# A change to a kernel

A Trainium2 kernel in raw Bass. Each change is traced through the code before it is run; then its result is given, and at the end why.

## The inputs

From the reference program:

~~~python
D_MODEL = 1024
BATCH = 1
SEQ = 256
DEPTH = 2
N_MIXERS = 2
N_GLA_LAYERS = (DEPTH + 1) // 2
N_ATTN_LAYERS = DEPTH // 2
GRID_W = 64
GLA_HEADS = 4
GLA_KEY_DIM = D_MODEL // 2
GLA_VAL_DIM = D_MODEL
GLA_DK = GLA_KEY_DIM // GLA_HEADS
GLA_DV = GLA_VAL_DIM // GLA_HEADS
GLA_GATE_RANK = 16
GLA_GATE_NORMALIZER = 16.0
GLA_CHUNK = 64
GLA_IN_DIM = 2 * GLA_KEY_DIM + 2 * GLA_VAL_DIM + 2 * GLA_GATE_RANK
ATTN_HEAD_DIM = 128
ATTN_Q_HEADS = D_MODEL // ATTN_HEAD_DIM
ATTN_KV_HEADS = 2
ATTN_GROUP = ATTN_Q_HEADS // ATTN_KV_HEADS
ATTN_QKV_DIM = (ATTN_Q_HEADS + 2 * ATTN_KV_HEADS) * ATTN_HEAD_DIM
QUERY_BLOCK = 128
ROPE_THETA = 10000.0
ROPE_PAIRS_PER_AXIS = ATTN_HEAD_DIM // 4
D_FF = 2816
CONV_WIDTH = 3
NORM_EPS = 1e-6
DEPTH_2 = 1
D_CONV = 1024
CONV_WIDTH_2 = 31
RWKV_HEAD = 64
RWKV_HEADS = D_MODEL // RWKV_HEAD
D_RWKV = RWKV_HEADS * RWKV_HEAD
DECAY_LORA = 64
AAA_LORA = 64
TS_WIDTH = 3 * D_RWKV + DECAY_LORA + AAA_LORA
RMS_EPS = 1e-6
LN_EPS = 1e-5
def setup_inputs(seed=0):
    out = dict(first_inputs(seed))
    for name, value in second_inputs(seed + 1).items():
        if name != "x":
            out[name + "_2"] = value
    return out
def setup_inputs(seed=0):
    import zlib
    import numpy as np
    out = dict(_drawn_inputs(seed))
    spreads = {}
    factors = {'norm_mix': 4.296,
     'norm_ffn': 5.729,
     'gla_b_gate_f': 2.891,
     'gla_b_gate_b': 2.954,
     'gla_norm': 8.0,
     'attn_q_norm': 23.378,
     'attn_k_norm': 28.658,
     'ffn_b_conv': 5.969,
     'ada_b_2': 8.0,
     'norm_g_2': 3.24,
     'conv_b_2': 64.0,
     'conv_ln_g_2': 64.0,
     'conv_ln_b_2': 64.0,
     'rwkv_w2_2': 64.0,
     'rwkv_a0_2': 8.0,
     'rwkv_a2_2': 3.282,
     'rwkv_k_k_2': 64.0,
     'rwkv_k_a_2': 8.0,
     'rwkv_gn_g_2': 52.12,
     'rwkv_gn_b_2': 64.0}
    for name, (base, spread) in spreads.items():
        noise = np.random.default_rng([zlib.crc32(name.encode()), seed]).standard_normal(out[name].shape)
        drawn = base * np.exp(spread * noise) if base else spread * noise
        out[name] = __import__('jax').numpy.asarray(drawn.astype(out[name].dtype))
    for name, factor in factors.items():
        out[name] = (out[name] * factor).astype(out[name].dtype)
    return out
~~~

## The kernel

This version passes the check below. Parts that the changes do not touch are left out, as marked.

~~~python
from contextlib import ExitStack
import numpy as np
import concourse.bass as bass
from concourse import mybir
F32 = mybir.dt.float32
F32R = mybir.dt.float32r
I32 = mybir.dt.int32
ALU = mybir.AluOpType
ACT = mybir.ActivationFunctionType
AX_X = mybir.AxisListType.X
P = 128
D = 1024
T = 256
KT = D // P
FF = 2816
FI = FF // 256
CH = 64
NC = T // CH
GH_ = 4
QH, KVH = 8, 2
RING = 3
# ... lines 22 to 25 left out
DECAY = -float(np.exp(np.float32(-0.5)))
# ... lines 27 to 50 left out
LAST = [_item for _s in range(-3, 9) for _item in STEP_BLOCKS[_s]]
PLACE = {_item: N_L3 + _i for _i, _item in enumerate(LAST)}
NAME_AT = {_n: _item for _item, _n in PLACE.items()}
N_COUT, N_ROUT, N_OUT = (PLACE[_name, 0] for _name in ("cout", "rout", "out"))
N_END = N_L3 + len(LAST)
QKV_ORDER = (4, 5, 0, 1, 2, 3)
def bank_of(n):
    if N_GIN + 8 <= n < N_GOUT:
        return 1
    if N_AOUT <= n < N_F1:
        return 5 + (n - N_AOUT) % RING
    if N_ROUT <= n < N_ROUT + 2:
        return 4 + n - N_ROUT
    return n % RING if n < N_L3 else n % 2
# ... lines 65 to 82 left out
NCST = _at
def constants():
# ... lines 85 to 104 left out
    src = s % CH
# ... lines 106 to 119 left out
        self.eng, self.sem, self.n, self.turn = eng, sem, 0, None
# ... lines 121 to 137 left out
def program(nc, a, out):
    with ExitStack() as ctx:
# ... lines 140 to 142 left out
        def sem(name):
            if name not in sems:
                sems[name] = ctx.enter_context(nc.semaphore(name))
            return sems[name]
        X = sb("x", [P, KT, T])
        HF = sb("hf", [P, KT, T])
        xh_at = nc.sbuf_base + -nc.sbuf_base % 32
        XH, XL = sb("xh", [P, KT, T], F32R), sb("xl", [P, KT, T], F32R)
        XB = nc.alloc_sbuf_tensor_at("x_returned", [P, KT, T], F32, offset=xh_at)[:]
# ... lines 152 to 156 left out
        WH = sb("wh", [P, RING, KT, BW], F32R)
        WL = sb("wl", [P, RING, KT, BW], F32R)
# ... lines 159 to 171 left out
        C = sb("consts", [P, NCST])
        U = sb("u", [P, 2, 2, T + 2])
        RS = sb("rs", [P, T])
        small = sb("small", [P, 64])
        mod = sb("mod", [P, 32])
# ... lines 177 to 179 left out
        eps_rms, eps_ln, eps_gn, half_ln = (C[:, NCST - 4 + j:NCST - 3 + j] for j in range(4))
        PS = [ctx.enter_context(nc.psum_tensor(f"bank{i}", [P, 512], F32))[:] for i in range(4)]
# ... lines 182 to 186 left out
        def vec(name, j=0, n=1):
            return V[:, COL[name] + j:COL[name] + j + n]
        ident, ones, blk, rot = cst("ident"), cst("ones"), cst("blk"), cst("rot")
# ... lines 190 to 197 left out
        w_hi_ready, w_lo_ready, block_done = sem("w_hi_ready"), sem("w_lo_ready"), sem("block_done")
        evacuated = sem("evacuated")
        out_added = sem("out_added")
        consts_landed = sem("consts_landed")
        def split_hi(act, n, i=0):
            act.wait_ge(raw_landed[n % RING], 16 * (n // RING + 1) + 16 * i)
            if n >= RING:
                act.wait_ge(block_done, n - RING + 1 + RING * i)
            nc.scalar.activation(WH[:, n % RING, :, :], RAW[:, n % RING, :, :], ACT.Copy)\
                .then_inc(w_hi_ready, 1)
        def split_lo(eng, n, i=0):
            eng.wait_ge(w_hi_ready, n + 1 + RING * i)
            eng.tensor_tensor(WL[:, n % RING, :, :], RAW[:, n % RING, :, :],
                              WH[:, n % RING, :, :].bitcast(F32), ALU.subtract).then_inc(w_lo_ready, 1)
        def load(sp, n, src, i=0):
            if n >= RING:
                sp.wait_ge(w_lo_ready, n - RING + 1 + RING * i)
# ... lines 215 to 217 left out
            sp.dma_start(dst, src).then_inc(raw_landed[n % RING], 16)
        def split_hi_half(act, n, half):
            if half == 0:
                act.wait_ge(raw_landed[n % RING], 16 * (n // RING + 1))
                act.wait_ge(block_done, n - RING + 1)
# ... lines 223 to 226 left out
        def split_lo_half(dve, n, half):
# ... lines 228 to 232 left out
            if half:
                ins.then_inc(w_lo_ready, 1)
        def cols(w, c0):
            return w[:, c0:c0 + BW].rearrange("(k p) n -> p k n", p=P)
        def three(ps, wh, wl, xh, xl, start, stop, moving_weights=False):
            if moving_weights:
                nc.tensor.matmul(ps, xh, wh, start=start, stop=False)
                nc.tensor.matmul(ps, xh, wl, start=False, stop=False)
                return nc.tensor.matmul(ps, xl, wh, start=False, stop=stop)
            nc.tensor.matmul(ps, wh, xh, start=start, stop=False)
            nc.tensor.matmul(ps, wh, xl, start=False, stop=False)
            return nc.tensor.matmul(ps, wl, xh, start=False, stop=stop)
        def product(pe, n, bank, xh, xl, i=0, moving_weights=False, ready=None, between_halves=None):
            pe.wait_ge(w_lo_ready, n + 1 + RING * i)
            s = n % RING
            for m in range(2):
                ps = PS[bank][:, m * T:(m + 1) * T]
# ... lines 250 to 261 left out
            last.then_inc(block_done, 1)
# ... lines 263 to 276 left out
        def _(sp):
            sp.dma_start(X[:, :, :], a["x"]).then_inc(sem("x_landed"), 16)
            sp.dma_start(C[:, :], a["consts"]).then_inc(consts_landed, 16)
            sp.dma_start(V[:, :], a["vecs"]).then_inc(consts_landed, 16)
# ... lines 281 to 283 left out
            sp.dma_start(w_up[:, 0, :], a["gla_w_gate_up_f"]).then_inc(sem("rank_landed"), 16)
            sp.dma_start(w_up[:, 1, :], a["gla_w_gate_up_b"]).then_inc(sem("rank_landed"), 16)
# ... lines 286 to 290 left out
            def mlp(layer, n0):
                up, down = a["ffn_w_up"][layer], a["ffn_w_down"][layer]
                down_b = down.rearrange("(i k p) n -> i p k n", k=2, p=P)
                load(sp, n0, cols(up, 0))
                load(sp, n0 + 1, cols(up, FF))
                with sp.Fori(0, FI - 1) as i:
                    def upc(first):
                        return up[:, bass.ds(i * BW + (first + BW), BW)].rearrange("(k p) n -> p k n", p=P)
                    load(sp, n0 + 2, upc(0), i)
                    load(sp, n0 + 3, upc(FF), i)
                    load(sp, n0 + 4, down[bass.ds(i * BW, BW), :].rearrange("(k p) (c n) -> p k c n", p=P, n=BW), i)
                load(sp, n0 + 3 * FI - 1, down[(FI - 1) * BW:FF, :].rearrange("(k p) (c n) -> p k c n", p=P, n=BW))
            mlp(0, N_F0)
            for j, part in enumerate(QKV_ORDER):
                load(sp, N_QKV + j, cols(a["attn_w_qkv"], part * BW))
            columns(a["attn_w_out"], N_AOUT, 0, 4)
            mlp(1, N_F1)
            sp.wait_ge(sem("attn_split"), QH)
            sp.dma_start(w_lora, w_in[:, 6 * D:6 * D + P].rearrange("(k p) n -> p k n", p=P))\
                .then_inc(sem("lora_landed"), 16)
            sp.dma_start(w2a2[0:64, :], a["rwkv_w2_2"]).then_inc(sem("lora_landed"), 16)
            sp.dma_start(w2a2[64:128, :], a["rwkv_a2_2"]).then_inc(sem("lora_landed"), 16)
            sources = {"val": (w_in, 0), "gate": (w_in, D), "og": (w_in, 2 * D), "r": (w_in, 3 * D),
                       "k": (w_in, 4 * D), "v": (w_in, 5 * D), "rog": (w_in, 6 * D + P),
                       "gc": (w_in, 7 * D + P), "gr": (w_in, 8 * D + P), "cout": (a["w_conv_out_2"], 0),
                       "rout": (a["w_rwkv_out_2"], 0), "out": (a["w_out_2"], 0)}
            for n in range(N_L3, N_END):
                name, j = NAME_AT[n]
                w, c0 = sources[name]
                load(sp, n, cols(w, c0 + j * BW))
                if (name, j) == ("val", 0):
                    sp.wait_ge(sem("normed"), 20)
                    sp.dma_start(a["x_aside"], X[:, :, :]).then_inc(sem("x_aside_stored"), 16)
                if (name, j) == ("cout", 3):
# ... lines 325 to 333 stand in the diff
        LA = tiles(24, 8)
        QD, KI, KE = tiles(32, 8), tiles(40, 8), tiles(48, 8)
        TMP8 = tiles(56, 8)
        OT = tiles(56, 8)
        SF = [tiles(24, 3), tiles(0, 3)]
        SBK = [tiles(27, 3), flat(3, 3).rearrange("p (a t) -> p a t", a=3)]
        KET = [flat(30, 2), flat(6, 2)]
        ATT = sb("att", [P, 2, P])
        ATTS = [ATT, HF[:, 6, :].rearrange("p (a t) -> p a t", a=2)]
        GSQ = [HF[:, 2 * h:2 * h + 2, :] for h in range(3)] + [tiles(44, 2)]
# ... lines 344 to 355 left out
        QK_AT = (8, 0, 2, 4, 6)
# ... lines 357 to 376 left out
        ST, RHS = ATT[:, 0, 0:64], ATT[:, 1, 0:64]
        GNS = w_r[:, :, :].rearrange("p k n -> p (k n)")
        LORA = RS
        HEADS = (slice(0, 64), slice(64, 128))
        ACROSS = ((HEADS[0], HEADS[1]), (HEADS[1], HEADS[0]))
        YM = X
        GC = V_
        U31 = flat(55, 9)[:, 0:KT * (T + 30)].rearrange("p (k t) -> p k t", k=KT)
        S8 = tiles(55, 8)
        CONV = HF
        GT = sb("gate_tiles", [P, 2, 2, T])
        TAPS = 31 * KT
        ada_ring = [flat(40 + 12 * h, 12) for h in range(2)]
        ada_rows = [flat(40 + 2 * h, 2) for h in range(2)]
        sc_col = small[:, 0:8]
        ada_v = a["ada_w_2"].rearrange("(k p) n -> p k n", p=P)
        @block.gpsimd
        def _(pool):
            pool.wait_ge(sem("rms_split"), 4)
            pool.wait_ge(sem("gla_out_split"), 2)
            for k in range(KT):
                if k >= 2:
                    pool.wait_ge(sem("ada_summed"), k - 1)
                pool.dma_start(ada_ring[k % 2], ada_v[:, k, :]).then_inc(sem(f"ada_landed{k % 2}"), 16)
# ... lines 401 to 405 left out
        def put_blocks(s, names, last=24):
# ... lines 407 to 418 left out
        for q, item in enumerate((("hi", N_ROUT + 2, 0), ("hi", N_ROUT + 2, 1), ("lo", N_ROUT + 2, 0),
                                  ("lo", N_ROUT + 2, 1))):
# ... lines 421 to 433 left out
        def _(pe):
            def sums(i):
                for g in range(4):
                    pe.wait_ge(sem("squares_ready"), 4 * i + g + 1)
                    for k in (2 * g, 2 * g + 1):
                        last = nc.tensor.matmul(PS[3][:, 0:T], ones, HF[:, k, :], start=k == 0, stop=k == KT - 1)
                last.then_inc(sem("square_sums"), 1)
            def early_product(i, n, bank):
                eh, el = EARLY[i]
                pe.wait_ge(w_lo_ready, n + 1)
                s = n % RING
                for m in range(2):
                    for k in range(KT):
# ... lines 447 to 450 left out
                        if m == 0 and k % 2:
                            pe.wait_ge(sem("squares_ready"), 4 * i + k // 2 + 1)
                            for kk in (k - 1, k):
                                summed = nc.tensor.matmul(PS[3][:, 0:T], ones, HF[:, kk, :], start=kk == 0,
                                                          stop=kk == KT - 1)
                            if k == KT - 1:
                                summed.then_inc(sem("square_sums"), 1)
                last.then_inc(block_done, 1)
            def out_projection(n0, a0, xh, xl, ready=None):
                for j in range(4):
                    if j >= RING:
                        pe.wait_ge(out_added, a0 + j - RING + 1)
                    product(pe, n0 + j, bank_of(n0 + j), xh, xl, ready=None if j else ready)
            def mlp(layer, n0, e0):
# ... lines 465 to 473 left out
                def down(n, s, i=0, first=False, last=False):
                    pe.wait_ge(w_lo_ready, n + 1 + RING * i)
                    pe.wait_ge(sem("hidden_split"), g0 + s + 1 + i)
                    wh = WH[:, n % RING, :, :].rearrange("p (k c) n -> p k (c n)", k=2)
                    wl = WL[:, n % RING, :, :].rearrange("p (k c) n -> p k (c n)", k=2)
                    for k in range(2):
                        for m in range(KT):
                            ps = PS[4 + m // 2][:, (m % 2) * T:(m % 2 + 1) * T]
# ... lines 482 to 484 left out
                            nc.tensor.matmul(ps, wh[:, k, ms], GH[:, k, :], start=start, stop=False,
                                             skip_group_check=True)
                            nc.tensor.matmul(ps, wh[:, k, ms], GL[:, k, :], start=False, stop=False,
                                             skip_group_check=True)
                            ins = nc.tensor.matmul(ps, wl[:, k, ms], GH[:, k, :], start=False, stop=stop,
                                                   skip_group_check=True)
                            if stop and m in (1, 3, 5):
                                ins.then_inc(sem("down_summed"), 1)
                    ins.then_inc(block_done, 1)
                if layer == 0:
                    pe.wait_ge(out_added, 3)
# ... lines 496 to 510 left out
            def ada(k):
                pe.wait_ge(sem(f"ada_landed{k % 2}"), 16 * (k // 2 + 1))
                if k == 0:
                    pe.wait_ge(sem("silu_c_ready"), 1)
                    pe.wait_ge(sem("rstd_ready"), 2)
# ... lines 516 to 595 left out
            def gla_gate(j, m):
                n = N_GIN + 8 + j
                if m == 0:
                    pe.wait_ge(w_lo_ready, n + 1)
# ... lines 600 to 604 left out
                if m:
                    last.then_inc(block_done, 1)
# ... lines 607 to 647 left out
            for j in range(6):
# ... lines 649 to 653 left out
                elif j == 1:
                    pe.wait_ge(sem("rstd_ready"), 3)
# ... lines 656 to 688 left out
            def out_part(j, half):
                n = N_AOUT + j
                if half == 0:
                    pe.wait_ge(w_lo_ready, n + 1)
                    if j == RING:
                        pe.wait_ge(out_added, 5)
                for k in range(4 * half, 4 * half + 4):
                    for m in range(2):
                        ps = PS[bank_of(n)][:, m * T:(m + 1) * T]
                        wh, wl = (w[:, n % RING, k, m * P:(m + 1) * P] for w in (WH, WL))
                        if j == 0 or half == 0:
                            pe.wait_ge(sem("attn_split"), k + 1)
                        nc.tensor.matmul(ps, wh, GH[:, k, :], start=k == 0 and m == 0, stop=False,
                                         skip_group_check=True)
                        nc.tensor.matmul(ps, wh, GL[:, k, :], start=False, stop=False, skip_group_check=True)
                        last = nc.tensor.matmul(ps, wl, GH[:, k, :], start=False, stop=k == KT - 1,
                                                skip_group_check=True)
                if half:
                    last.then_inc(block_done, 1)
# ... lines 708 to 740 left out
            def lora():
                pe.wait_ge(sem("lora_landed"), 48)
                for k in range(KT):
                    last = nc.tensor.matmul(PS[3][:, 0:T], w_lora[:, k, :], HF[:, k, :], start=k == 0, stop=k == KT - 1)
                last.then_inc(sem("lora_rows"), 1)
            def bank_freed(n):
                if n < N_L3 + 2:
                    return
                if N_ROUT <= n < N_ROUT + 2:
                    pe.wait_ge(sem("inverse_ready"), 8)
                    return
                m = max(k for k in range(N_L3, n) if bank_of(k) == bank_of(n))
                if m < N_COUT:
                    pe.wait_ge(evacuated, taken(m))
                elif m < N_ROUT:
                    pe.wait_ge(sem("cout_used"), m - N_COUT + 1)
                elif m < N_OUT:
                    pe.wait_ge(sem("rout_used"), m - N_ROUT + 1)
                else:
                    pe.wait_ge(out_added, 8 + m - N_OUT + 1)
            def operands(n, m, k):
                s, ms = n % RING, slice(m * P, (m + 1) * P)
                hi, lo = {"cout": (CYH, CYL), "rout": (YH, XL), "out": (GH, GL)}.get(NAME_AT[n][0], (XH, XL))
                return (PS[bank_of(n)][:, m * T:(m + 1) * T], WH[:, s, k, ms], WL[:, s, k, ms], hi[:, k, :],
                        lo[:, k, :])
            def unit(n, u):
                if u == 0:
                    pe.wait_ge(w_lo_ready, n + 1)
                    bank_freed(n)
                m = u // 4
                for k in (2 * (u % 4), 2 * (u % 4) + 1):
                    if n == N_L3 and m == 0 and k % 2 == 0:
# ... lines 773 to 780 stand in the diff
            def rout_part(j, k):
                n = N_ROUT + j
                if k == 0:
                    pe.wait_ge(w_lo_ready, n + 1)
                    bank_freed(n)
                pe.wait_ge(sem("rwkv_split"), k + 1)
                for m in range(2):
                    ps, wh, wl, xh, xl = operands(n, m, k)
                    nc.tensor.matmul(ps, wh, xh, start=k == 0 and m == 0, stop=False, skip_group_check=True)
                    nc.tensor.matmul(ps, wh, xl, start=False, stop=False, skip_group_check=True)
                    last = nc.tensor.matmul(ps, wl, xh, start=False, stop=k == KT - 1, skip_group_check=True)
                if k == KT - 1:
                    last.then_inc(block_done, 1)
            def whole(n):
                for u in range(8):
                    unit(n, u)
            def ln(step):
                if step == 0:
                    pe.wait_ge(sem("conv_done"), 1)
                    pe.wait_ge(sem("gn_rstd"), 5)
                    for g in range(KT):
                        last = nc.tensor.matmul(PS[2][:, 0:T], ones, CONV[:, g, :], start=g == 0, stop=g == KT - 1)
                    last.then_inc(sem("ln_sums"), 1)
                if step == 3:
                    pe.wait_ge(sem("ln_squares"), 1)
                    for g in range(KT):
                        last = nc.tensor.matmul(PS[2][:, 0:T], ones, S8[:, g, :], start=g == 0, stop=g == KT - 1)
# ... lines 808 to 850 left out
            def middle(p, r):
                sc = SC[p % 2]
                if r == 0:
# ... lines 854 to 857 left out
                    for x, name in enumerate(("scores_b", "scores_k")):
                        for c in range(NC):
                            for rows in HEADS:
                                ps = PS[4 + x][rows, :].rearrange("p (y c t) -> p y c t", y=2, c=NC)
# ... lines 862 to 864 left out
                elif r == 1:
# ... lines 866 to 878 left out
                    for rows, other in ACROSS:
                        nc.tensor.matmul(PS[4][other, 0:T], ident[rows, rows], XT0[rows, :], start=True, stop=False,
                                         skip_group_check=True)
# ... lines 882 to 916 left out
            def chain(p, r):
# ... lines 918 to 920 left out
                if hop == 0:
# ... lines 922 to 937 left out
                    if c:
                        for rows in HEADS:
                            nc.tensor.matmul(PS[7][rows, oc], ST[rows, :], kr[rows, 1, c, :], start=False, stop=False,
                                             skip_group_check=True)
# ... lines 942 to 949 left out
                else:
# ... lines 951 to 955 left out
                    if c < NC - 1:
                        for x in range(2):
                            for rows in HEADS:
                                last = nc.tensor.matmul(PS[3][rows, 128:192], TK[p % 2][rows, c, x, :],
                                                        uv[x][rows, c, :], start=x == 0, stop=x == 1,
                                                        skip_group_check=True)
                        last.then_inc(sem("update_summed"), 1)
                    for x in range(2):
                        for rows in HEADS:
                            last = nc.tensor.matmul(PS[7][rows, oc], uv[x][rows, c, :], sc[x][rows, 1, c, :],
                                                    start=c == 0 and x == 0, stop=x == 1, skip_group_check=True)
# ... lines 967 to 969 left out
            whole(N_L3)
            lora()
            whole(N_L3 + 1)
            whole(N_L3 + 2)
            for s in range(-2, 9):
                for r in range(12):
                    if r == 2 and 0 <= s + 1 < 8:
                        turn_v(s + 1)
                    if 0 <= s < 8:
                        chain(s, r)
                    if 0 <= s + 1 < 8:
                        middle(s + 1, r)
                    slot(s, r)
                    if s + 2 < 8:
# ... lines 984 to 994 stand in the diff
            def ck(ap):
                return ap.rearrange("p (c t) -> p c t", c=NC)
            def logs_and_exps():
                nc.scalar.preload_act_table_set("natural_log_exp_and_others")
            def rsqrt(dst, sums, scale, eps, name):
                ch.step(nc.scalar.activation(dst, sums, ACT.Ln, scale=scale, bias=eps))
                nc.scalar.activation(dst, dst, ACT.Exp, scale=-0.5).then_inc(sem(name), 1)
            def squares(i, src=X):
                for g in range(4):
                    if i:
                        act.wait_ge(sem("x_ready"), 4 * (i - 1) + g + 1)
                    nc.scalar.activation(HF[:, 2 * g:2 * g + 2, :], src[:, 2 * g:2 * g + 2, :], ACT.Square)\
                        .then_inc(sem("squares_ready"), 1)
            def early(i, w):
                for g in range(4):
                    act.wait_ge(sem("x_ready"), 4 * (i - 1) + g + 1)
                    for k in (2 * g, 2 * g + 1):
                        ins = nc.scalar.activation(EARLY[i][0][:, k, :], X[:, k, :], ACT.Identity, scale=vec(*w(k)))
                    ins.then_inc(sem("early_hi"), 1)
                    nc.scalar.activation(HF[:, 2 * g:2 * g + 2, :], X[:, 2 * g:2 * g + 2, :], ACT.Square)\
                        .then_inc(sem("squares_ready"), 1)
            def norm_split(i, last=False, then=None):
                logs_and_exps()
                act.wait_ge(sem("square_sums"), i + 1)
                rsqrt(RS, PS[3][:, 0:T], 1.0 / D, eps_rms, "rstd_ready")
                if last:
                    return
                if then is not None:
                    split_hi(act, then)
                for g in range(4):
                    act.wait_ge(sem("normed"), 4 * i + g + 1)
                    nc.scalar.activation(XH[:, 2 * g:2 * g + 2, :], HF[:, 2 * g:2 * g + 2, :], ACT.Copy)\
                        .then_inc(sem("rms_hi"), 1)
            def take(n, j, e0, dst, func=ACT.Copy, scale=1.0):
                if n + 2 < N_END:
                    split_hi(act, n + 2)
                act.wait_ge(block_done, n + 1)
                src = PS[bank_of(n)][:, :].rearrange("p (m t) -> p m t", m=2)
                nc.scalar.activation(dst, src, func, scale=scale).then_inc(evacuated, 1)
# ... lines 1034 to 1040 left out
            def hidden_copy(g0, s, n, i=0):
                act.wait_ge(sem("hidden_ready"), g0 + s + 1 + i)
                nc.scalar.activation(GH[:, 0:2, :], HID, ACT.Copy).then_inc(sem("hidden_hi"), 1)
            def mlp(layer, n0):
                g0 = layer * FI
                def take_val(n, s, i=0):
                    act.wait_ge(block_done, n + 1 + RING * i)
                    if s:
                        act.wait_ge(sem("val_convolved"), g0 + s + i)
                    nc.scalar.activation(U[:, 0, :, 1:T + 1], PS[0][:, :].rearrange("p (m t) -> p m t", m=2),
                                         ACT.Copy).then_inc(evacuated, 1)
                def take_gate(n, s, i=0):
                    act.wait_ge(block_done, n + 1 + RING * i)
                    if s:
                        act.wait_ge(sem("gate_convolved"), g0 + s + i)
                    nc.scalar.activation(U[:, 1, :, 1:T + 1], PS[1][:, :].rearrange("p (m t) -> p m t", m=2),
                                         ACT.Copy).then_inc(evacuated, 1)
# ... lines 1058 to 1060 left out
                with act.Fori(0, FI - 1) as i:
# ... lines 1062 to 1064 left out
                    act.wait_ge(block_done, n0 + 2 + RING * i)
# ... lines 1066 to 1070 left out
                act.wait_ge(block_done, n0 + 3 * FI - 1)
# ... lines 1072 to 1078 left out
            nc.scalar.activation(small[:, 0:8], vec("c_2", 0, 8), ACT.Silu).then_inc(sem("silu_c_ready"), 1)
# ... lines 1080 to 1098 left out
            nc.scalar.activation(QD, HF, ACT.Exp, scale=1.0 / 16).then_inc(sem("gla_exps"), 1)
            nc.scalar.activation(KI, HF, ACT.Exp, scale=-1.0 / 16).then_inc(sem("gla_exps"), 1)
# ... lines 1101 to 1105 left out
            nc.scalar.activation(KE, KE, ACT.Exp, scale=1.0 / 16).then_inc(sem("gla_exps"), 1)
            for j in range(4):
                take(N_GIN + 4 + j, j, E_GIN, VT[:, :, j * 256:(j + 1) * 256])
            def turn_taken(h):
# ... lines 1110 to 1114 left out
                nc.scalar.activation(KET[h % 2], PS[4][:, :], ACT.Copy).then_inc(sem("ket_taken"), 1)
            turn_taken(0)
            for h in range(GH_):
# ... lines 1118 to 1121 left out
                act.wait_ge(block_done, n + 1)
# ... lines 1123 to 1125 left out
                nc.scalar.activation(OT[:, 2 * h:2 * h + 2, :], PS[0][:, :].rearrange("p (v t) -> p v t", v=2),
                                     ACT.Copy).then_inc(sem("gla_out_taken"), 1)
# ... lines 1128 to 1131 left out
                nc.scalar.activation(GSQ[h], o, ACT.Square).then_inc(sem("gla_squares"), 1)
# ... lines 1133 to 1146 left out
            nc.scalar.activation(ada_rows[0], PS[2][:, :], ACT.Copy).then_inc(sem("ada_rows_ready"), 1)
            nc.scalar.activation(ada_rows[1][0:64, :], PS[3][0:64, :], ACT.Copy).then_inc(sem("ada_rows_ready"), 1)
            early(2, lambda k: ("norm_mix", 8 + k))
            norm_split(2)
            def qk_square(e):
                x = QK[:, QK_AT[e]:QK_AT[e] + 2, :]
                act.wait_ge(evacuated, E_QKV + (e + 2 if e else 1))
                nc.scalar.activation(SQ10[:, 2 * e:2 * e + 2, :], x, ACT.Square).then_inc(sem("qk_squares"), 1)
            def qk_rsqrt(*groups):
                for e in groups:
                    act.wait_ge(sem("qk_square_sums"), e + 1)
                    ch.done(nc.scalar.activation(SQ10[:, 2 * e:2 * e + 2, :],
                                                 PS[3 + e][:, :].rearrange("p (m t) -> p m t", m=2), ACT.Ln,
                                                 scale=1.0 / P, bias=eps_rms))
                for e in groups:
                    ch.all()
                    nc.scalar.activation(SQ10[:, 2 * e:2 * e + 2, :], SQ10[:, 2 * e:2 * e + 2, :], ACT.Exp,
                                         scale=-0.5).then_inc(sem("qk_rstd"), 1)
            for j in range(6):
# ... lines 1166 to 1168 left out
                elif j == 1:
                    split_hi(act, n + 2)
                    act.wait_ge(block_done, n + 1)
                    act.wait_ge(sem("rstd_columns"), 1)
                    act.wait_ge(evacuated, E_QKV + 1)
                    for tt in range(2):
                        last = nc.scalar.activation(VA[:, tt, :], PS[bank_of(n)][:, tt * T:(tt + 1) * T], ACT.Identity,
                                                    scale=small[:, 52 + tt:53 + tt])
# ... lines 1177 to 1191 left out
            def out_hi(h):
                act.wait_ge(sem("attn_out"), h + 1)
                nc.scalar.activation(GH[:, h, :], PS[0][:, 0:T], ACT.Copy).then_inc(sem("attn_hi"), 1)
            for h in range(QH):
# ... lines 1196 to 1198 left out
                for tt in range(2):
                    last = nc.scalar.activation(PR[h % 2][:, tt, :], PS[3 + h % 2][:, tt * T:(tt + 1) * T], ACT.Exp,
                                                bias=small[:, 44 + 2 * (h % 2) + tt:45 + 2 * (h % 2) + tt],
                                                scale=float(P) ** -0.5,
# ... lines 1203 to 1224 left out
            nc.scalar.activation(U[:, 1, 0, 1:T + 1], PS[3][:, 0:T], ACT.Copy).then_inc(sem("lora_taken"), 1)
            act.wait_ge(sem("lora_shifted"), 1)
            nc.scalar.activation(LORA[0:64, :], LORA[0:64, :], ACT.Tanh).then_inc(sem("lora_ready"), 1)
            def split_hi_whole(n):
                split_hi_half(act, n, 0)
                split_hi_half(act, n, 1)
# ... lines 1231 to 1235 left out
            def take_block(n):
                name, j = NAME_AT[n]
                js = slice(2 * j, 2 * j + 2)
                if n >= N_COUT:
                    return
                act.wait_ge(block_done, n + 1)
                ps = PS[bank_of(n)][:, :].rearrange("p (m t) -> p m t", m=2)
# ... lines 1243 to 1249 left out
                elif name in "rkv":
# ... lines 1251 to 1258 left out
                    for m in range(2):
                        last = nc.scalar.activation(RKV[:, first + m, :], ps[:, m, :], ACT.Identity,
                                                    scale=MU1[:, first + m:first + m + 1])
                    last.then_inc(evacuated, 1)
                elif name == "val":
                    act.wait_ge(sem("u31_zeroed"), 1)
                    nc.scalar.activation(U31[:, js, 30:], ps, ACT.Copy).then_inc(evacuated, 1)
                elif name == "rog":
# ... lines 1267 to 1269 left out
                    nc.scalar.activation(ROG[j % 2], ps, ACT.Silu).then_inc(evacuated, 1)
                elif name == "gr":
                    act.wait_ge(sem("x_aside_stored"), 16)
                    table(name)
                    nc.scalar.activation(YM[:, js, :], ps, ACT.Sigmoid).then_inc(evacuated, 1)
                elif name == "gc":
# ... lines 1276 to 1278 left out
                    nc.scalar.activation(GC[:, js, :], ps, ACT.Sigmoid).then_inc(evacuated, 1)
            def ln(step):
                if step == 2:
                    act.wait_ge(sem("conv_centred"), 1)
                    nc.scalar.activation(S8, CONV, ACT.Square).then_inc(sem("ln_squares"), 1)
# ... lines 1284 to 1306 left out
            def rwkv_y_hi(p):
                act.wait_ge(sem("rwkv_y"), p + 1)
                nc.scalar.activation(YH[:, p, :], R_[:, p, :], ACT.Copy).then_inc(sem("rwkv_y_hi"), 1)
            def front(p, r):
# ... lines 1311 to 1329 left out
                elif r == 6:
# ... lines 1331 to 1334 left out
                    nc.scalar.activation(BKA[:, 1, :, :, :].rearrange("p e c t -> p (e c t)"), flat(33, 2), ACT.Exp,
                                         scale=-DECAY).then_inc(sem("bk_exps"), 1)
# ... lines 1337 to 1341 left out
            def gn(p, r):
                if r == 8:
# ... lines 1344 to 1346 left out
                    nc.scalar.activation(GNS, R_[:, p, :], ACT.Square).then_inc(sem("gn_squares"), 1)
# ... lines 1348 to 1357 left out
            def middle(p, r):
# ... lines 1359 to 1365 left out
                elif r % 2 == 1:
                    lev = r // 2 - 1
                    act.wait_ge(sem("x_summed"), 6 * p + lev + 2)
                    if lev < 4:
                        nc.scalar.activation(XX.rearrange("p (a t) -> p a t", a=2), PSX[:, :, 0:T], ACT.Copy)\
                            .then_inc(sem("x_inv_ready"), 1)
                    else:
                        nc.scalar.activation(XTF[p % 2], PS[4][:, 0:T], ACT.Copy).then_inc(sem("inverse_ready"), 1)
            def chain(p, r):
                c, hop = divmod(r, 3)
                if hop == 0:
                    act.wait_ge(sem("rhs_summed"), 4 * p + c + 1)
                    nc.scalar.activation(RHS, PS[3][:, 0:64], ACT.Copy).then_inc(sem("rhs_ready"), 1)
                elif hop == 1:
                    act.wait_ge(sem("u_summed"), 4 * p + c + 1)
                    nc.scalar.activation(UU[:, c, :], PS[3][:, 64:128], ACT.Copy).then_inc(sem("u_ready"), 1)
                elif c == NC - 1:
                    act.wait_ge(sem("rwkv_out_summed"), p + 1)
                    nc.scalar.activation(R_[:, p, :], PS[7][:, 0:T], ACT.Copy).then_inc(sem("o_taken"), 1)
# ... lines 1385 to 1388 left out
            for s in range(-2, 9):
                for r in range(12):
                    if 0 <= s < 8:
                        chain(s, r)
                    if r == 2 and 0 <= s + 1 < 8:
                        turned_v(s + 1)
                    if 0 <= s + 1 < 8:
                        middle(s + 1, r)
                    slot(s, r)
                    if s + 2 < 8:
                        front(s + 2, r)
                    if 1 <= s:
                        gn(s - 1, r + 6 if s == 8 else r)
# ... lines 1402 to 1415 stand in the diff
            v = nc.vector
            def spread(ap, shape):
                return ap.broadcast_to(shape)
            def norm(i, w, modulate=False, last=False, src=X, first_weights=False, between=None):
                dve.wait_ge(sem("rstd_ready"), i + 1)
                def low(g):
                    gs = slice(2 * g, 2 * g + 2)
                    dve.wait_ge(sem("rms_hi"), 4 * i + g + 1)
                    v.tensor_tensor(XL[:, gs, :], HF[:, gs, :], XH[:, gs, :].bitcast(F32), ALU.subtract)\
                        .then_inc(sem("rms_split"), 1)
                for g in range(4):
                    for k in (2 * g, 2 * g + 1):
                        ins = v.scalar_tensor_tensor(HF[:, k, :], src[:, k, :], vec(*w(k)), RS[:, :], ALU.mult, ALU.mult)
                    if modulate:
                        ch.step(ins)
                        for k in (2 * g, 2 * g + 1):
                            ins = v.tensor_scalar(HF[:, k, :], HF[:, k, :], mod[:, 24 + k:25 + k], mod[:, k:k + 1],
                                                  ALU.mult, ALU.add)
                    ins.then_inc(sem("normed"), 1)
                    if g == 1 and first_weights:
                        lo(0)
                    if g and not last:
                        low(g - 1)
                    if between and g == 1:
                        between()
                if not last:
                    low(3)
# ... lines 1443 to 1449 left out
            def times_rstd(dst, bank):
                v.tensor_tensor(dst, PS[bank][:, :].rearrange("p (m t) -> p m t", m=2),
                                spread(RS.unsqueeze(1), [P, 2, T]), ALU.mult).then_inc(evacuated, 1)
# ... lines 1453 to 1455 left out
            def add_projection(n0, a0, dst, early, lo_from=0):
                for j in range(4):
                    if j >= lo_from:
                        lo(n0 + j + 2)
                    dve.wait_ge(block_done, n0 + j + 1)
                    ps = PS[bank_of(n0 + j)][:, :].rearrange("p (m t) -> p m t", m=2)
                    d = dst[:, 2 * j:2 * j + 2, :]
                    v.tensor_tensor(d, d, ps, ALU.add).then_inc(out_added, 1)
                    dve.wait_ge(out_added, a0 + j + 1)
                    dve.sem_inc(sem("x_ready"), 1)
# ... lines 1466 to 1468 left out
            def first_val(n0):
                dve.wait_ge(block_done, n0 + 1)
                times_rstd(U[:, 0, :, 1:T + 1], 2)
            def mlp(layer, n0, e0, early=None):
# ... lines 1473 to 1502 left out
                dve.wait_ge(block_done, n0 + 2)
# ... lines 1504 to 1519 left out
                for q in range(4):
                    if q < 3:
                        dve.wait_ge(sem("down_summed"), 3 * layer + q + 1)
                    else:
                        dve.wait_ge(block_done, n0 + 3 * FI)
                    x = X[:, 2 * q:2 * q + 2, :]
                    v.tensor_tensor(x, x, PS[4 + q][:, :].rearrange("p (m t) -> p m t", m=2), ALU.add)\
                        .then_inc(sem("x_ready"), 1)
# ... lines 1528 to 1534 left out
            dve.sem_inc(sem("u_zeroed"), 1)
# ... lines 1536 to 1626 left out
            def first_keys():
                dve.wait_ge(block_done, N_QKV + 1)
# ... lines 1629 to 1632 left out
            def qk_norm(*groups):
                for e in groups:
                    gs = slice(QK_AT[e], QK_AT[e] + 2)
# ... lines 1636 to 1638 left out
            def rope(*groups):
                for e in groups:
                    gs = slice(QK_AT[e], QK_AT[e] + 2)
# ... lines 1642 to 1702 left out
            v.tensor_scalar(MU1, vec("rwkv_mu_2", 0, 25), -1.0, 1.0, ALU.mult, ALU.add).then_inc(sem("mu_ready"), 1)
# ... lines 1704 to 1713 left out
            def use_block(n):
                name, j = NAME_AT[n]
                js = slice(2 * j, 2 * j + 2)
# ... lines 1717 to 1728 left out
                elif name == "og":
# ... lines 1730 to 1735 left out
                    dve.sem_inc(sem("conv_y"), 1)
                elif name == "cout":
                    dve.wait_ge(block_done, n + 1)
                    v.tensor_tensor(GC[:, js, :], GC[:, js, :], PS[bank_of(n)][:, :].rearrange("p (m t) -> p m t", m=2),
                                    ALU.mult).then_inc(sem("cout_used"), 1)
# ... lines 1741 to 1745 left out
            def taps(first, last):
# ... lines 1747 to 1760 left out
                if last == TAPS:
                    ch.all()
                    dve.sem_inc(sem("conv_done"), 1)
# ... lines 1764 to 1776 left out
            def slot(s, r):
                for item in between.get((s, r), ()):
# ... lines 1779 to 1782 left out
                    elif item[0] == "conv_y_lo":
                        js = slice(2 * item[1], 2 * item[1] + 2)
# ... lines 1785 to 1861 left out
            def chain(p, r):
                c, hop = divmod(r, 3)
                if hop == 2 and c < NC - 1:
# ... lines 1865 to 1867 left out
                    else:
                        ins = v.scalar_tensor_tensor(ST, ST, DECR[:, p % 3, c:c + 1], PS[3][:, 128:192],
                                                     ALU.mult, ALU.add)
# ... lines 1871 to 1874 left out
            for s in range(-2, 9):
                for r in range(12):
# ... lines 1877 to 1881 left out
                    if s + 2 < 8:
                        front(s + 2, r)
                    if 1 <= s:
                        gn(s - 1, r + 6 if s == 8 else r)
                    if (s, r) == (7, 4):
                        dve.wait_ge(block_done, N_COUT)
                        rwkv_y_lo(0, 6)
                    if (s, r) == (8, 1):
                        rwkv_y_lo(6, 7)
            rwkv_y_lo(7, 8)
# ... lines 1892 to 1900 stand in the diff
                v.tensor_tensor(YM[:, js, :], YM[:, js, :], PS[bank_of(n)][:, :].rearrange("p (m t) -> p m t", m=2),
# ... lines 1902 to 1925 stand in the diff
    import concourse.bacc as bacc
    from concourse.bass_utils import run_bass_kernel_spmd as run
    x = np.asarray(inputs["x"])
    arrays = {
        "in_x": np.ascontiguousarray(x[0].T.reshape(KT, P, T).transpose(1, 0, 2)),
        "in_vecs": np.ascontiguousarray(
            np.concatenate([np.asarray(inputs[n]).reshape(-1, P) for n, _ in VECS], axis=0).T),
        "in_consts": constants(),
    }
# ... lines 1935 to 1946 left out
    return np.ascontiguousarray(y.transpose(1, 0, 2).reshape(D, T).T)[None]
~~~

## The check

Each version is built for the chip and then run in the instruction-level simulator with its race detector on. The run must end, and the outputs must be finite and agree with the reference within bounds. A version can fail by a data race, a semaphore race, a deadlock, NaN or inf, wrong values, a read of memory that it has not written, or a refusal by the build. The simulator fills memory that was never written with NaN and refuses most reads of bytes that still belong to an earlier tile.

## Change 1, to the kernel above

~~~diff
--- before.py
+++ after.py
@@ -325,9 +325,10 @@
                     sp.wait_ge(block_done, N_COUT)
                     sp.wait_ge(sem("x_aside_stored"), 16)
                     sp.dma_start(XB, a["x_aside"]).then_inc(sem("x_back"), 16)
-            sp.wait_ge(sem("result_ready"), 1)
-            sp.dma_start(out, HF[:, :, :]).then_inc(sem("result_stored"), 16)
-            sp.wait_ge(sem("result_stored"), 16)
+            for g in range(4):
+                sp.wait_ge(sem("result_pairs"), g + 1)
+                sp.dma_start(out[:, 2 * g:2 * g + 2, :], HF[:, 2 * g:2 * g + 2, :]).then_inc(sem("result_stored"), 16)
+            sp.wait_ge(sem("result_stored"), 64)
         Q, K = tiles(0, 4), tiles(4, 4)
         VT = BIG[:, 1, :, :].rearrange("p (a b) t -> p a (b t)", a=2)
         SG = tiles(16, 8)
@@ -773,8 +774,6 @@
                         pe.wait_ge(sem("rms_split"), 16 + k // 2 + 1)
                     if n == N_COUT and m == 0 and k % 2 == 0:
                         pe.wait_ge(sem("conv_y_split"), k // 2 + 1)
-                    if n == N_OUT and m == 0 and k % 2 == 0:
-                        pe.wait_ge(sem("m_split"), k // 2 + 1)
                     last = three(*operands(n, m, k), k == 0, k == KT - 1)
                 if u == 7:
                     last.then_inc(block_done, 1)
@@ -984,11 +983,39 @@
                         front(s + 2, r)
                     if 1 <= s:
                         gn(s - 1, r + 6 if s == 8 else r)
+            def out_first(n):
+                pe.wait_ge(w_lo_ready, n + 1)
+                bank_freed(n)
+                for k in range(KT):
+                    if k % 2 == 0:
+                        pe.wait_ge(sem("m_split"), k // 2 + 1)
+                    for m in range(2):
+                        ps, wh, wl, xh, xl = operands(n, m, k)
+                        nc.tensor.matmul(ps, wh, xh, start=k == 0 and m == 0, stop=False, skip_group_check=True)
+                        nc.tensor.matmul(ps, wh, xl, start=False, stop=False, skip_group_check=True)
+                        last = nc.tensor.matmul(ps, wl, xh, start=False, stop=k == KT - 1, skip_group_check=True)
+                last.then_inc(block_done, 1)
+            def out_last(n):
+                pe.wait_ge(w_lo_ready, n + 1)
+                bank_freed(n)
+                for m in range(2):
+                    for k in range(KT):
+                        last = three(*operands(n, m, k), k == 0, k == KT - 1)
+                    last.then_inc(sem("out_last"), 1)
+            def final_sums():
+                for k in range(KT):
+                    pe.wait_ge(sem("final_squares"), k + 1)
+                    last = nc.tensor.matmul(PS[3][:, 0:T], ones, HF[:, k, :], start=k == 0, stop=k == KT - 1)
+                last.then_inc(sem("square_sums"), 1)
             for j in range(2):
                 rout_part(j, KT - 1)
-            for n in range(N_ROUT + 2, N_END):
-                whole(n)
-            sums(5)
+            whole(N_ROUT + 2)
+            whole(N_ROUT + 3)
+            out_first(N_OUT)
+            whole(N_OUT + 1)
+            whole(N_OUT + 2)
+            out_last(N_OUT + 3)
+            final_sums()
         @block.scalar
         def _(act):
             ch = Chain(act, sem("act_steps"))
@@ -1402,14 +1429,29 @@
                     if 2 <= s and r == 0:
                         rwkv_y_hi(s - 2)
             rwkv_y_hi(7)
-            split_hi_whole(N_ROUT + 3)
-            for j in range(4):
+            def m_hi(j):
                 act.wait_ge(sem("m_ready"), j + 1)
                 nc.scalar.activation(GH[:, 2 * j:2 * j + 2, :], YM[:, 2 * j:2 * j + 2, :], ACT.Copy)\
                     .then_inc(sem("m_hi"), 1)
-                split_hi_whole(N_OUT + j)
-            squares(5, XB)
-            norm_split(5, last=True)
+            split_hi_whole(N_ROUT + 3)
+            m_hi(0)
+            m_hi(1)
+            split_hi_whole(N_OUT)
+            split_hi_whole(N_OUT + 1)
+            m_hi(2)
+            m_hi(3)
+            split_hi_whole(N_OUT + 2)
+            split_hi_whole(N_OUT + 3)
+            logs_and_exps()
+            for k in range(KT):
+                act.wait_ge(sem("x_final"), k + 1)
+                nc.scalar.activation(HF[:, k, :], XB[:, k, :], ACT.Square).then_inc(sem("final_squares"), 1)
+                if k < KT - 1:
+                    nc.scalar.activation(XB[:, k, :], XB[:, k, :], ACT.Copy, scale=vec("final_g_2", k))
+            nc.scalar.activation(XB[:, KT - 1, :], XB[:, KT - 1, :], ACT.Copy, scale=vec("final_g_2", KT - 1))\
+                .then_inc(sem("x_weighted"), 1)
+            act.wait_ge(sem("square_sums"), 6)
+            rsqrt(RS, PS[3][:, 0:T], 1.0 / D, eps_rms, "rstd_ready")
         @block.vector
         def _(dve):
             ch = Chain(dve, sem("dve_steps"))
@@ -1892,9 +1934,7 @@
             def split_lo_whole(n):
                 split_lo_half(dve, n, 0)
                 split_lo_half(dve, n, 1)
-            dve.wait_ge(sem("cout_used"), 4)
-            split_lo_whole(N_ROUT + 3)
-            for j in range(4):
+            def mix(j):
                 n, js = PLACE["rout", j], slice(2 * j, 2 * j + 2)
                 dve.wait_ge(evacuated, taken(PLACE["gr", j]))
                 dve.wait_ge(block_done, n + 1)
@@ -1902,24 +1942,46 @@
                                 ALU.mult).then_inc(sem("rout_used"), 1)
                 dve.wait_ge(sem("rout_used"), j + 1)
                 v.tensor_tensor(YM[:, js, :], YM[:, js, :], GC[:, js, :], ALU.add).then_inc(sem("m_ready"), 1)
+            def m_lo(j):
+                js = slice(2 * j, 2 * j + 2)
                 dve.wait_ge(sem("m_hi"), j + 1)
                 v.tensor_tensor(GL[:, js, :], YM[:, js, :], GH[:, js, :].bitcast(F32), ALU.subtract)\
                     .then_inc(sem("m_split"), 1)
-                split_lo_whole(N_OUT + j)
+            dve.wait_ge(sem("cout_used"), 4)
+            mix(0)
+            mix(1)
+            split_lo_whole(N_ROUT + 3)
+            m_lo(0)
+            m_lo(1)
+            split_lo_whole(N_OUT)
+            mix(2)
+            split_lo_whole(N_OUT + 1)
+            mix(3)
+            m_lo(2)
+            m_lo(3)
+            split_lo_whole(N_OUT + 2)
+            split_lo_whole(N_OUT + 3)
             dve.wait_ge(sem("x_back"), 16)
             for j in range(4):
                 n = PLACE["out", j]
-                dve.wait_ge(block_done, n + 1)
+                if j < 3:
+                    dve.wait_ge(block_done, n + 1)
                 for m in range(2):
                     k = 2 * j + m
+                    if j == 3:
+                        dve.wait_ge(sem("out_last"), m + 1)
                     ins = v.scalar_tensor_tensor(XB[:, k, :], PS[bank_of(n)][:, m * T:(m + 1) * T],
                                                  mod[:, 16 + k:17 + k], XB[:, k, :], ALU.mult, ALU.add)
-                ins.then_inc(out_added, 1)
-                dve.wait_ge(out_added, 8 + j + 1)
-                dve.sem_inc(sem("x_ready"), 1)
-            norm(5, lambda k: ("final_g_2", k), last=True, src=XB)
-            dve.wait_ge(sem("normed"), 24)
-            dve.sem_inc(sem("result_ready"), 1)
+                    ins.then_inc(sem("x_final"), 1)
+                if j < 2:
+                    dve.wait_ge(sem("x_final"), 2 * j + 2)
+                    dve.sem_inc(out_added, 1)
+            dve.wait_ge(sem("x_weighted"), 1)
+            dve.wait_ge(sem("rstd_ready"), 6)
+            for g in range(4):
+                gs = slice(2 * g, 2 * g + 2)
+                v.tensor_tensor(HF[:, gs, :], XB[:, gs, :], spread(RS.unsqueeze(1), [P, 2, T]), ALU.mult)\
+                    .then_inc(sem("result_pairs"), 1)
 _WEIGHTS = ["gla_w_in", "gla_w_gate_up_f", "gla_w_gate_up_b", "gla_w_out", "attn_w_qkv", "attn_w_out", "ada_w_2",
             "w_in_2", "w_conv_out_2", "rwkv_w2_2", "rwkv_a2_2", "w_rwkv_out_2", "w_out_2"]
 def kernel(**inputs):
~~~

### Trace

1. The diff in order. SP: one store gated on `result_ready` becomes four pair stores gated on `result_pairs`, closed by `result_stored` 64. PE `unit`: the `m_split` wait for N_OUT goes. PE: `out_first`, `out_last` (signals `out_last`, not `block_done`) and `final_sums` (PS[3], `final_squares`, `square_sums`) are new. ACT: `m_hi` calls and weight splits are reordered; eight Squares into HF, eight in-place scalings of XB, then `rsqrt` into RS. DVE: `mix`/`m_lo` are reordered; the XB update signals `x_final` per tile; for j == 3 it waits `out_last`; the result is XB times RS into HF.

2. SP. `result_pairs` is raised only by four DVE multiplies in order, so g+1 names pairs 0..g. The four DMAs share `result_stored`, and the Trainium skill's DMA page warns that partial counts across DMAs sharing a semaphore prove nothing. The only wait is for 64 = 4 × 16, the full total, so nothing partial is trusted.

3. Can the reordered splits deadlock? With N_OUT = N_ROUT+4: ACT `split_hi_whole(N_ROUT+3)` needs `block_done` N_ROUT+1, given by `rout_part(0, 7)`. DVE `mix(0)`, `mix(1)` need rout blocks 0 and 1, both run before the new PE tail. ACT `m_hi(0)`, `m_hi(1)` follow. `split_hi_whole(N_OUT)` needs block N_ROUT+1; `split_hi_whole(N_OUT+1)` needs block N_ROUT+2, which PE runs with weights split in the earlier slots and a bank freed by `cout_used`, already waited for by DVE. The cycle does not form here.

4. The second half of that chain. DVE `split_lo_whole(N_ROUT+3)` releases PE's N_ROUT+3; `mix(2)` needs block N_ROUT+2. `out_first` needs `w_lo_ready` N_OUT+1, `rout_used` 3 from `mix(2)`, then `m_split` 1..4. `m_split` 3 and 4 need `m_hi` 3 and 4, which ACT issues after `split_hi_whole(N_OUT+1)`. The remaining high splits need `block_done` N_OUT and N_OUT+1, delivered by `whole(N_ROUT+3)` and `out_first`. Everything advances.

5. Freeing of banks 0 and 1 for the out blocks. N_OUT+2 waits `out_added` 9 and N_OUT+3 waits 10. DVE does `dve.sem_inc(out_added, 1)` for j = 0 and 1 after `x_final` 2 and 4, on top of the 8 from the two earlier projections. The counts agree. No increment is missing because of `j < 2`: no later block reuses the banks. `block_done` is no longer raised for N_OUT+3, and the only printed waiter on N_OUT+4, the DVE j = 3 trip, is now guarded by `if j < 3`.

6. `out_first` accumulation. Both halves of one bank are open together; `start=k == 0 and m == 0` is the only `first_mm`. It clears the bits over the whole bank, so m = 1's first matmul finds clear bits and overwrites, as the PSUM page's first idiom for shared banks describes. Values are right. Removing the `m_split` wait from `unit` is covered because `out_first` waits all four before N_OUT+1 starts.

7. ACT tail. `Square` of XB[:, k] waits `x_final` k+1; the in-place Copy, next on the same engine, then reads and overwrites XB[:, k]. DVE never touches that tile again until `x_weighted`. That increment sits on the last of the copies. The operand `scale=vec(...)` is a [P,1] pointer, and the ScalarE page allows pointer scale. Whether the builder takes it with Copy rather than Identity is not shown and is not held against the change. Squares land in HF before `final_sums` reads: `final_squares` k+1 orders each tile.

8. RS and HF at the end. `square_sums` is 6 on the sixth group; `rsqrt` steps through `ch` between Ln and Exp and raises `rstd_ready` to 6. DVE waits both `x_weighted` 1 and `rstd_ready` 6 before overwriting HF, and the latter follows PE's last read of HF. Values are x·g·rstd, as before.

9. `out_last` against its reader. PE runs `for m in range(2): for k in range(KT): last = three(*operands(n, m, k), ...)` and then `last.then_inc(sem("out_last"), 1)`. `operands` gives `PS[bank_of(n)][:, m * T:(m + 1) * T]`, and `bank_of(N_OUT+3)` depends only on n. Each half is 256 × 4 = 1024 bytes of one 2048-byte bank, over all 128 partitions. After m = 0's 24 matmuls `out_last` is 1.

10. Does anything hold PE back from m = 1 until DVE has read m = 0? DVE's j = 3, m = 0 trip waits `dve.wait_ge(sem("out_last"), m + 1)` = 1 and reads `PS[bank_of(n)][:, 0:256]`. PE has no wait between the two halves: `pe.wait_ge(w_lo_ready, n + 1)` and `bank_freed(n)` both precede the loop. It issues 24 more matmuls writing columns 256:512 of that same bank while DVE reads columns 0:256.

11. Do disjoint columns close it? No: the Trainium skill's PSUM page says that a TensorE write and a VectorE read in one bank and quadrant collide even at disjoint columns, and tells authors to guard by bank. Here all four quadrants are shared.

12. Could timing keep them apart? DVE has only the two j = 2 updates to do after `block_done` N_OUT+3, while PE spends 24 matmuls on m = 0, so DVE is normally parked at `out_last` 1 and starts as m = 1 starts. By contrast, `mix(2)` reads N_ROUT+2's bank while PE writes N_ROUT+3's, the other parity, and the j = 0..2 updates wait for the whole block. Only the j = 3 read overlaps.

13. Weighing. Deadlock, counts, values and the HF/XB/RS handoffs close. What stays open is the unordered PE write and DVE read of one PSUM bank in block N_OUT+3, met on practically every schedule. The forecast is a PSUM bank conflict; the remaining doubt is whether the detector judges by bank or by bytes.

Verdict before the run: it fails with a data race (chance of passing: 24 in 100).

### Result

The version failed with a data race.

~~~text
PsumBankConflict: PSUM bank conflict (core 0): DVE READ(bank1) and the earlier PE WRITE(bank1) both use PSUM bank 1, partitions 0-31, and nothing orders them: the earlier instruction is PE instruction #8855 and engine DVE is only synchronized with PE instructions through #8836.
Prior Instruction I-8880 :  PE Matmult out=[dt.float32@bank1_set+256:[[512, 128], [1, 256]]] in=[dt.float32r@gh_50_set+1536:[[2048, 128], [1, 256]], dt.float32r@wh_set+3712:[[6144, 128], [1, 128]]] start_tensor_calc=False stop_tensor_calc=False tile_size=(128, 128) tile_position=(0, 0) 
Current Instruction I-12463 : DVE TensorScalarPtr wait:S[out_last]>=1 out=[dt.float32@x_returned_49_set+1536:[[2048, 128], [1, 256]]] in=[dt.float32@bank1_set:[[512, 128], [1, 256]], dt.float32@mod_set+22:[[32, 128], [1, 1]], dt.float32@x_returned_49_set+1536:[[2048, 128], [1, 256]]] op0=AluOpType.mult reverse0=False op1=AluOpType.add reverse1=False apply_transpose=False is_tensor_scalar_addr=False is_scalar_tensor_tensor=True is_tensor_tensor_scan=False negate_second_output=False  update:S[x_final]++1
~~~

## Trying a fix

Steps 10 and 11 found this: the DVE read under `out_last` >= 1 is the j = 3, m = 0 update, and PE's write to bank1 at +256 is m = 1. The halves need separate banks; bank 4 is free, since N_OUT already waited for `rout_used` 3.

~~~diff
--- before.py
+++ after.py
@@ -1001,5 +1001,8 @@
                 for m in range(2):
                     for k in range(KT):
-                        last = three(*operands(n, m, k), k == 0, k == KT - 1)
+                        ps, *factors = operands(n, m, k)
+                        if m:
+                            ps = PS[4][:, T:2 * T]
+                        last = three(ps, *factors, k == 0, k == KT - 1)
                     last.then_inc(sem("out_last"), 1)
             def final_sums():
@@ -1971,5 +1974,6 @@
                     if j == 3:
                         dve.wait_ge(sem("out_last"), m + 1)
-                    ins = v.scalar_tensor_tensor(XB[:, k, :], PS[bank_of(n)][:, m * T:(m + 1) * T],
+                    bank = 4 if j == 3 and m else bank_of(n)
+                    ins = v.scalar_tensor_tensor(XB[:, k, :], PS[bank][:, m * T:(m + 1) * T],
                                                  mod[:, 16 + k:17 + k], XB[:, k, :], ALU.mult, ALU.add)
                     ins.then_inc(sem("x_final"), 1)
~~~

PE's second half now writes bank 4 while DVE reads bank 1, and `out_last` 2 orders the read of bank 4. Its previous reader, `mix(0)`, is covered by PE's wait for `rout_used` 3, and `start` at k = 0 begins a fresh sum there. No semaphore count changes. The remaining risk is a fault that the first one hid, such as the ACT `Copy` with a pointer scale or the final stores; nothing printed shows one. Chance of passing: 85 in 100.

The patched version passed the check.

The pass confirms that bank 4 is usable there and that XB scaled by `ACT.Copy` with a pointer gives values within bounds; the patched version was not run on a chip. The patch cures the fault: PE's second half and DVE's first read now use different banks, with no added wait, and the early start of the last update stays. Separate banks were not the only cure: a wait for `out_last` 2 before both reads would also order them after PE's writes, but it would give up that early start. Both hunks belong together and were tested together; no other printed place shows the same slip.

## Why change 1 failed

The rule is the Trainium skill's, on its PSUM page: a TensorE write and a VectorE read of one bank and quadrant must not overlap, even at disjoint columns. On a chip an overlap raises PSUM_COLLISION, and colliding readers mostly get wrong data. Not run.

Before the change, DVE waited at `dve.wait_ge(block_done, n + 1)`, which PE raised only after both halves of the block.

The trace in hindsight. The forecast was right. Steps 9 to 11 decided it: one signal between two halves of one bank, no wait before the second, and a rule by bank. The counts of step 9, 24 matmuls per half, of step 5, `out_added` 9 and 10, and of step 2, `result_stored` 64, hold.

Step 13's "practically every schedule" rests on step 12's guess about timing; the message reports missing order, not measured overlap. Step 3's "weights split in the earlier slots" rests partly on left-out lines.

The first result settles step 13's doubt: the detector judges by bank, since the two accesses share no columns. It also shows that the build took `ACT.Copy` with a pointer scale, step 7's doubt. The patched version kept that scaling and passed, so its values agree with the reference within bounds.

To carry over. When a change signals a reader after part of a PSUM bank is done, check whether the producer still writes that bank with nothing that orders the write against the read: disjoint columns in the same quadrants do not separate the accesses of two engines, whichever two of TensorE, ScalarE and VectorE they are.
